# A change to a kernel

A Trainium2 kernel in raw Bass. Each change is traced through the code before it is run; then its result is given, and at the end why.

## The inputs

From the reference program:

~~~python
D_MODEL = 1024
BATCH = 1
SEQ = 256
DEPTH = 2
HEAD_DIM = 64
NSA_HEADS = 6
NSA_KV_GROUPS = 2
NSA_REP = NSA_HEADS // NSA_KV_GROUPS
N_BRANCH = 3
CMP_LEN = 32
CMP_STRIDE = 16
CMP_HIDDEN = 2 * HEAD_DIM
SEL_BLOCK = 64
SEL_TOP_N = 16
WINDOW = 512
NSA_Q_BLOCK = 32
MLA_HEADS = 5
MLA_Q_RANK = 256
MLA_KV_RANK = 128
MLA_NOPE_DIM = 64
MLA_ROPE_DIM = 32
MLA_V_DIM = 64
ATTN_Q_BLOCK = 128
RET_HEADS = 5
RET_CHUNK = 128
ROPE_THETA = 500000.0
PARTIAL_ROPE_DIM = HEAD_DIM // 4
RET_THETA = 10000.0
D_FF = 4 * D_MODEL
NORM_EPS = 1e-6
NEG_INF = -1e30
FORCE_SCORE = 1e9
NSA_Q_W = NSA_HEADS * HEAD_DIM
NSA_KV_W = NSA_KV_GROUPS * HEAD_DIM
NSA_GATE_W = NSA_HEADS * N_BRANCH
MLA_OUT_W = MLA_HEADS * MLA_V_DIM
RET_W = RET_HEADS * HEAD_DIM
MIX_WIDTH = NSA_Q_W + MLA_OUT_W + RET_W
IN_SIZES = (NSA_Q_W, NSA_KV_W, NSA_KV_W, NSA_KV_W, NSA_KV_W, NSA_KV_W, NSA_KV_W, NSA_GATE_W,
            MLA_Q_RANK, MLA_KV_RANK, MLA_ROPE_DIM, RET_W, RET_W, RET_W, RET_W)
CTX_LEN = 256
def setup_inputs(seed=0):
    out = dict(first_inputs(seed))
    for name, value in second_inputs(seed + 1).items():
        if name != "x":
            out[name + "_2"] = value
    return out
def setup_inputs(seed=0):
    import zlib
    import numpy as np
    out = dict(_drawn_inputs(seed))
    spreads = {}
    factors = {'ln1_gain': 2.784,
     'cmp_pos_k': 8.0,
     'mla_q_norm': 8.0,
     'mla_kv_norm': 8.0,
     'ret_gn_gain': 6.633,
     'final_gain': 2.807,
     'ctx_2': 3.464,
     'ab_b_ada_2': 8.0,
     'ab_norm_g_2': 8.0,
     'ab_conv_b_2': 8.0,
     'ab_ln_g_2': 8.0,
     'ab_ln_b_2': 8.0,
     'ab_q_norm_g_2': 8.0,
     'ab_k_norm_g_2': 8.0,
     'cd_b_ada_2': 8.0,
     'cd_norm_g_2': 7.008,
     'cd_rpb_2': 8.0}
    for name, (base, spread) in spreads.items():
        noise = np.random.default_rng([zlib.crc32(name.encode()), seed]).standard_normal(out[name].shape)
        drawn = base * np.exp(spread * noise) if base else spread * noise
        out[name] = __import__('jax').numpy.asarray(drawn.astype(out[name].dtype))
    for name, factor in factors.items():
        out[name] = (out[name] * factor).astype(out[name].dtype)
    return out
~~~

## The kernel

This version passes the check below. Parts that the changes do not touch are left out, as marked.

~~~python
from contextlib import ExitStack, contextmanager
import numpy as np
import concourse.bass as bass
from concourse import mybir
F32 = mybir.dt.float32
F32R = mybir.dt.float32r
I32 = mybir.dt.int32
ALU = mybir.AluOpType
ACT = mybir.ActivationFunctionType
AX = mybir.AxisListType
P = 128
D = 1024
# ... lines 13 to 30 left out
NSA_H, NSA_G, NSA_R = 6, 2, 3
MLA_H, MLA_NOPE, MLA_PE, MLA_QK = 5, 64, 32, 96
RET_H = 5
# ... lines 34 to 40 left out
N_CMP = (SEQ - 32) // 16 + 1
CMP_LP = 16
ROPE_P, ROPE_M, ROPE_R = (0, 8), (8, 24), (24, 56)
ROPE_N = 56
# ... lines 45 to 58 left out
COL_GROUPS, GROUP_COLS = 4, 32
# ... lines 60 to 69 left out
        self.engine, self.done, self.n = engine, done, 0
# ... lines 71 to 74 left out
def slab_plan():
    halves, first, first_part, n_parts = [], {}, {}, 0
# ... lines 77 to 80 left out
        first[key], first_part[key] = len(halves), n_parts
# ... lines 82 to 100 left out
def build_program(nc, dram, out):
    plan, first, first_part = slab_plan()
    with ExitStack() as ctx:
        def sbuf(name, shape, dt=F32):
            return ctx.enter_context(nc.sbuf_tensor(name, shape, dt))
# ... lines 106 to 109 left out
        ident = sbuf("ident", [P, P])
# ... lines 111 to 127 left out
        banks = ctx.enter_context(nc.psum_tensor("banks", [P, 8, BANK], F32))
        half_landed = [ctx.enter_context(nc.semaphore(f"half_landed{i}")) for i in range(SLOTS)]
        half_used = ctx.enter_context(nc.semaphore("half_used"))
# ... lines 131 to 161 left out
        def split_hi(act, key, q):
# ... lines 163 to 167 left out
            nc.scalar.copy(w_hi[:, n % PARTS, :], part_source(key, q)).then_inc(hi_ready, 1)
# ... lines 169 to 177 left out
        for layer in range(DEPTH):
# ... lines 179 to 189 left out
        def part(key, q):
# ... lines 191 to 198 left out
        def adapt_products(pe, key, j, bank, signal=True):
            for h in range(2):
                i = first[key] + 2 * j + h
                w = ring[:, i % SLOTS, :].rearrange("p (k n) -> p k n", k=KC // 2)
                half_here(pe, i)
                for kk in range(KC // 2):
                    rows = slice(kk * GROUP_COLS, (kk + 1) * GROUP_COLS)
                    mm = nc.tensor.matmul(banks[rows, bank, :], cond_pad[:, h * (KC // 2) + kk, :], w[:, kk, :],
                                          start=(h == 0), stop=(h == 1))
                if signal:
                    mm.then_inc(half_used, 1)
        def keep_adapted(act, key, j, bank, rows):
            act.wait_ge(half_used, first[key] + 2 * j + 2)
            return nc.scalar.copy(rows, banks[:, bank, :])
# ... lines 213 to 226 left out
        def keep_busy(bank, n):
            for _ in range(n):
                nc.tensor.matmul(banks[:, bank, 0:P], ident[:], ident[:], start=True, stop=True)
# ... lines 230 to 236 left out
        def stage(*names):
            n_stages[0] += 1
            sems = [nc.alloc_semaphore(f"{n}_{n_stages[0]}") for n in names]
            yield sems
            nc.clear_and_free_semaphores(sems)
            nc.all_engine_barrier()
        def accumulate(dst, pairs):
            n = len(pairs)
            for i, (lhsT, rhs) in enumerate(pairs):
                mm = nc.tensor.matmul(dst, lhsT, rhs, start=(i == 0), stop=(i == n - 1))
            return mm
        NORM_SIGNALS = ("squares_summed", "norm_step", "norm_rstd", "scaled", "scaled_too", "x_turned", "norm_high",
                        "norm_whole", "norm_low")
        def norm_programs(signals, hidden, tiles, scales, shifts=None, spare=None, load_rest=None, power=None, gain=None,
# ... lines 251 to 300 left out
            def two_norms_on_gpsimd(pool):
                step = InOrder(pool, norm_step)
                first, second, product = rstd[:, 0:2], rstd[:, 2:4], rstd[:, 4:6]
                pool.wait_ge(raw_summed, 2)
                step(nc.gpsimd.tensor_scalar(first, sums[:, 0:2], 1.0 / D, EPS, ALU.mult, ALU.add))
                nc.gpsimd.tensor_tensor(first, first, minus_half[:, 0:2], ALU.pow).then_inc(norm_rstd, 1)
# ... lines 307 to 312 left out
                nc.gpsimd.tensor_tensor(product, first, second, ALU.mult).then_inc(norm_rstd, 1)
# ... lines 314 to 377 left out
            def turn(bank_of):
                for c in range(bank_of * shared, (bank_of + 1) * shared):
                    for n, t in enumerate(tiles):
                        src = mixed if shifts is not None else x
                        mm = nc.tensor.transpose(turned(c)[:, n * P:(n + 1) * P], src[:, t, c * P:(c + 1) * P], ident[:])
                mm.then_inc(x_turned, 1)
# ... lines 384 to 451 left out
        def transpose_groups(groups, burst, behind=None):
            key, burst_bank, rows = burst
            with stage("turned", "copied0", "copied1") as (turned, copied0, copied1), nc.Block() as block:
                @block.sync
                def _(sp):
                    load_behind(sp, key, 1)
                    if behind is not None:
                        behind(sp)
                @block.tensor
                def _(pe):
                    for g, (blocks, _) in enumerate(groups):
                        if g >= 8:
                            pe.wait_ge((copied0, copied1)[g % 2], (g - 8) // 2 + 1)
                        for j, src in enumerate(blocks):
                            w = src.shape[-1]
                            mm = nc.tensor.transpose(banks[0:w, g % 8, j * P:(j + 1) * P], src, ident[:])
                        mm.then_inc(turned, 1)
                    if burst_bank < len(groups):
                        pe.wait_ge((copied0, copied1)[burst_bank % 2], burst_bank // 2 + 1)
                    adapt_products(pe, key, 0, burst_bank)
                @block.vector
                def _(dve):
                    for g, (_, copies) in enumerate(groups):
                        if g % 2 == 0:
                            dve.wait_ge(turned, g + 1)
                            for copy in copies:
                                last = copy(nc.vector, banks[:, g % 8, :])
                            last.then_inc(copied0, 1)
                @block.scalar
                def _(act):
                    for g, (_, copies) in enumerate(groups):
                        if g % 2 == 1:
                            act.wait_ge(turned, g + 1)
                            for copy in copies:
                                last = copy(nc.scalar, banks[:, g % 8, :])
                            last.then_inc(copied1, 1)
                    keep_adapted(act, key, 0, burst_bank, rows)
        def copy_out(engine, dst, src, scale=None, bias=None):
# ... lines 490 to 527 left out
        def ctx_chunks(signals, hidden, at, scale, shift, spare):
# ... lines 529 to 532 left out
            def turn():
                for c in range(KC):
                    for t in (2, 3):
                        mm = nc.tensor.transpose(chunk(c)[:, (t - 2) * P:(t - 1) * P],
                                                 mixed[:, t, c * P:(c + 1) * P], ident[:])
                    if c % 2 == 1:
                        mm.then_inc(ctx_turned, 1)
# ... lines 540 to 561 left out
        def project_features(key, hidden, fgT, qT, kT, v_rows, silu_z, fourier_y, tables, load_bias, mask_bias, norm_of,
# ... lines 563 to 568 left out
            with stage("evacuated", "bias_here", "tables_here", "gates_here", "tanh_ready", "channels_ready",
# ... lines 570 to 573 left out
                    nc.sbuf_tensor("cd_whole", [P, 2, SEQ], F32) as spare, \
                    nc.sbuf_tensor("tanh_z", [P, 4, SEQ], F32) as tanh_z, nc.Block() as block:
# ... lines 576 to 629 left out
                def _(act):
                    norm["scalar"](act)
                    def copy_products(s):
# ... lines 633 to 645 left out
                        if s >= Z:
                            if s > Z:
                                act.wait_ge(evacuated, Z + 1)
                            nc.scalar.activation(z_half(tanh_z, s), z_banks(s), ACT.Tanh,
                                                 scale=0.5).then_inc(tanh_ready, 1)
# ... lines 651 to 670 left out
                def _(dve):
                    norm["vector"](dve)
                    def gate(s):
                        dve.wait_ge(tanh_ready, s - Z + 1)
# ... lines 675 to 777 left out
        def attend(units, buffers, aside=None, aside_scalar=None):
            probs, probsT, nmax, total, inverse = buffers
            n_units = len(units)
            S, T, O = 0, 4, 6
            TURN, VALUES, WEIGH = 2, 4, 5
            SUMS = 6
            with stage("scores_ready", "max_ready", "probs_ready", "probs_turned",
# ... lines 785 to 789 left out
                def _(pe):
# ... lines 791 to 801 left out
                    def turn(i):
                        pe.wait_ge(probs_ready, i + 1)
                        if i >= 2:
                            pe.wait_ge(turned_copied, i - 1)
                        for c in range(units[i]["width"] // P):
                            mm = nc.tensor.transpose(banks[:, T + i % 2, c * P:(c + 1) * P],
                                                     probs[:, i % 3, c * P:(c + 1) * P], ident[:])
                        mm.then_inc(probs_turned, 1)
# ... lines 810 to 828 left out
                def _(dve):
                    noted = [0]
                    def note(instruction):
                        noted[0] += 1
                        instruction.then_inc(dve_step, 1)
                        return noted[0]
                    def step_both(i, w):
# ... lines 836 to 848 left out
                        if gates is not None:
                            dve.wait_ge(dve_step, inverted)
# ... lines 851 to 855 left out
                        if done is not None:
                            dve.wait_ge(dve_step, inverted)
# ... lines 858 to 862 left out
                    def row_max(i, unit, src, r):
# ... lines 864 to 868 left out
                        if m < n:
                            so_far = nmax[:, i % SUMS, r + 1:r + 2]
                            dve.wait_ge(dve_step, note(nc.vector.tensor_reduce(so_far, src[:, c0 + m:c0 + n], AX.X,
# ... lines 872 to 880 left out
                def _(act):
# ... lines 882 to 893 left out
                    def copy_turned(i):
# ... lines 895 to 898 left out
                        nc.scalar.copy(probsT[:, i % 2, 0:w], banks[:, T + i % 2, 0:w]).then_inc(turned_copied, 1)
# ... lines 900 to 906 left out
        def attend_turned(units, buffers, finish_vector, finish_scalar):
# ... lines 908 to 910 left out
            S, T = 0, 4
            TURN, VALUES, SCALE = 3, 5, 2
            SUMS = 6
            with stage("scores_ready", "max_ready", "probs_ready", "scaled", "probs_turned", "turned_copied",
# ... lines 915 to 918 left out
                def _(pe):
# ... lines 920 to 930 left out
                    def turn(i):
                        pe.wait_ge(scaled, i + 1)
                        if i >= 2:
                            pe.wait_ge(turned_copied, i - 1)
                        for c in range(units[i]["width"] // P):
                            mm = nc.tensor.transpose(banks[:, T + i % 2, c * P:(c + 1) * P],
                                                     probs[:, i % HELD, c * P:(c + 1) * P], ident[:])
                        mm.then_inc(probs_turned, 1)
# ... lines 939 to 954 left out
                    for i in range(n_units + VALUES + 1):
                        if i % 2 == 1 and i + 1 < n_units:
                            scores(i + 1)
                            if i == 1:
                                keep_busy(T + 1, 8)
                        if TURN <= i < n_units + TURN:
                            turn(i - TURN)
                        if i % 2 == 1 and 0 <= i - VALUES < n_units:
                            values(i - VALUES)
                    keep_busy(0, 6)
                @block.vector
                def _(dve):
                    noted = [0]
                    def note(instruction):
                        noted[0] += 1
                        instruction.then_inc(dve_step, 1)
# ... lines 971 to 977 left out
                    def row_max(i, src, r):
# ... lines 979 to 983 left out
                        if m < n:
                            so_far = nmax[:, i % SUMS, r + 1:r + 2]
                            dve.wait_ge(dve_step, note(nc.vector.tensor_reduce(so_far, src[:, c0 + m:c0 + n], AX.X,
# ... lines 987 to 993 left out
                    def scale(w):
                        for r, (_, _, c0, n, _, _, _) in enumerate(units[w]["rows"]):
# ... lines 996 to 998 left out
                    for i in range(n_units + VALUES + 4):
# ... lines 1000 to 1004 left out
                        if 0 <= w < n_units:
                            dve.wait_ge(dve_step, inverted)
# ... lines 1007 to 1009 left out
                def _(act):
                    def exponential(i):
# ... lines 1012 to 1017 left out
                        for r, (_, _, c0, n, _, _, _) in enumerate(units[i]["rows"]):
# ... lines 1019 to 1022 left out
                    def copy_turned(i):
# ... lines 1024 to 1027 left out
                        nc.scalar.copy(probsT[:, i % TURNED, 0:w], banks[:, T + i % 2, 0:w]).then_inc(turned_copied, 1)
# ... lines 1029 to 1036 left out
        def rope_steps(dve, step, v, cos, sin, half, temps):
            T, H = v.shape[1], v.shape[2]
            shape = [P, T, H, half]
            c = cos.unsqueeze(2).broadcast_to(shape)
            s = sin.unsqueeze(2).broadcast_to(shape)
# ... lines 1042 to 1052 left out
        def first_block():
            with ExitStack() as local:
                def sb(name, shape, dt=F32):
                    return local.enter_context(nc.sbuf_tensor(name, shape, dt))
# ... lines 1057 to 1060 left out
                gn_gain = sb("gn_gain", [P, RET_H * HD])
                cosT, sinT = sb("cosT", [P, TT, ROPE_N]), sb("sinT", [P, TT, ROPE_N])
                nmax, total, inverse = (sb(n, [P, 6, 2]) for n in ("nmax", "total", "inverse"))
                k2 = sb("k2", [P, 2, NSA_G, P])
                flat = sb("flat", [P, 2, CMP_LP, GROUP_COLS])
                kcT, head_mask = sb("kcT", [P, NSA_G * N_CMP]), sb("head_mask", [NSA_H * N_CMP, NSA_H])
                vc = mixed[0:NSA_H * N_CMP, 2, SEQ:D].rearrange("p (g n) -> p g n", g=NSA_G)
                branch = sb("branch", [P, 2, TT * 18])
                decay = sb("decay", [P, RET_H, 3 * P])
                scratch = mixed[:, 2:4, :].rearrange("p a b -> p (a b)")
                def mixers(layer, sb2, proj, qn, kvn, pos_of):
                    fT = sb2("fT", [P, 11, SEQ])
                    mqT, mkT = (sb2(n, [MLA_QK, MLA_H, SEQ]) for n in ("mqT", "mkT"))
                    mla_q, mla_k = (sb2(n, [P, TT, MLA_H * MLA_QK]) for n in ("mla_q", "mla_k"))
                    mla_v = sb2("mla_v", [P, TT, MLA_H * HD])
                    latents = sb2("latents", [P, 3, SEQ])
# ... lines 1077 to 1084 stand in the diff
                        for h0 in range(0, MLA_H, 2):
                            hs = range(h0, min(h0 + 2, MLA_H))
                            blocks = [src[:, t, h * MLA_QK:(h + 1) * MLA_QK] for h in hs for t in range(TT)]
                            n = len(blocks) * P
                            def copy(engine, bank, dst=dst, h0=h0, hs=hs, n=n, scale=scale):
                                return copy_out(engine, dst[:, h0:h0 + len(hs), :],
                                                bank[0:MLA_QK, 0:n].rearrange("p (h s) -> p h s", h=len(hs)),
                                                scale)
                            groups.append((blocks, [copy]))
                    compress_and_retain(layer, proj, fT, kcT, vc, cmp_add, cmp_keep, branch, decay, four, groups)
                    units = []
                    for b, v0 in enumerate((VSLC0, VWIN0)):
                        for pair in range(3):
                            for g in range(NSA_G):
                                lanes = slice(g * HD, (g + 1) * HD)
                                units.append(causal_unit(
                                    fT[lanes, pair, :], fT[lanes, 9 + b, :],
# ... lines 1102 to 1105 left out
                    for h in range(MLA_H):
                        units.append(causal_unit(
                            mqT[:, h, :], mkT[:, h, :], [mla_v[:, t, h * HD:(h + 1) * HD] for t in range(TT)],
# ... lines 1109 to 1127 left out
                with nc.Block() as block:
                    @block.sync
                    def _(sp):
                        for t in range(TT):
                            sp.dma_start(x[:, t, :], dram["x"][:, t, :]).then_inc(x_here, 16)
                        sp.dma_start(ident[:], dram["ident"]).then_inc(tables_here, 16)
                        sp.dma_start(feats[:], dram["feats"]).then_inc(tables_here, 16)
                    @block.gpsimd
                    def _(pool):
                        nc.gpsimd.memset(minus_half[:], -0.5)
                        nc.gpsimd.memset(flat[:], 0.0)
                        nc.gpsimd.memset(kcT[:], 0.0)
# ... lines 1140 to 1149 left out
                def find_angles(dve, step, angles_ready):
# ... lines 1151 to 1162 left out
                    for part in (hi, 2 * np.pi - hi):
                        step(nc.vector.scalar_tensor_tensor(out=ang, in0=turns, scalar=-part, in1=ang,
# ... lines 1165 to 1174 left out
                    nc.vector.tensor_reduce(select[:], ident[:].rearrange("p (j n) -> p n j", j=COL_GROUPS),
                                            AX.X, ALU.add)
                    nc.vector.tensor_reduce(head_mask[:], ident[0:NSA_H * N_CMP, 0:NSA_H * N_CMP].rearrange(
# ... lines 1178 to 1183 left out
                for layer in range(DEPTH):
                    f = feats[:, layer, :]
                    ln1, ln2, qn, kvn = f[:, 0:8], f[:, 8:16], f[:, 16:18], f[:, 18:19]
                    pos_of = (f[:, 19:35], f[:, 35:51])
                    with scope(layer) as sb2:
                        proj = sb2("proj", [P, TT, N_IN + 14])
                        with scope(layer) as sb3:
                            hidden = [sb3(n, [P, KC, SEQ], F32R) for n in ("h_hi", "h_lo")]
                            widths = [min(BANK, N_IN - i * BANK) for i in range(W_IN_SLABS)]
                            project_and_prepare(layer, hidden, widths, proj, sb3("turning", [P, 4, 640]), cosT, sinT,
                                                gn_gain, branch, find_angles, (ang, quarter), ((0, 1), [ln1]),
                                                None if layer else load_rest)
                        mixers(layer, sb2, proj, qn, kvn, pos_of)
# ... lines 1197 to 1207 left out
        def scope(layer):
            with ExitStack() as local:
                yield lambda name, shape, dt=F32: local.enter_context(nc.sbuf_tensor(f"{name}_{layer}", shape, dt))
# ... lines 1211 to 1224 left out
        def project_and_prepare(layer, hidden, widths, proj, four, cosT, sinT, gn_gain, branch, find_angles,
                                angles, norm_of, load_rest):
            key, n_slabs = ("w_in", layer), len(widths)
            temps = [four[:, i, :] for i in range(4)]
            with stage("evacuated", "dve_step", "pool_step", "sums_ready", "rstd_ready", "tanh_ready", "gain_here",
                       "cond_tanh", "angles_ready", "angles_turned", "tile_done", *NORM_SIGNALS) as (
                    evacuated, dve_step, pool_step, sums_ready, rstd_ready, tanh_ready, gain_here, cond_tanh,
# ... lines 1232 to 1234 left out
                def _(sp):
                    norm["sync"](sp)
                    sp.dma_start(gn_gain[:], dram["gn_gain"][layer:layer + 1, :].broadcast_to([P, RET_H * HD])
# ... lines 1238 to 1242 left out
                def _(pe):
# ... lines 1244 to 1249 left out
                    keep_busy(7, 8)
                @block.scalar
                def _(act):
# ... lines 1253 to 1264 left out
                    for q in range(4 * n_slabs):
                        split_own(split_hi, act, key, q)
                        if layer == 0 and q == 10:
                            act.wait_ge(angles_ready, 1)
                            nc.scalar.activation(sinT[:], angles[0], ACT.Sin)
                            nc.scalar.activation(cosT[:], angles[1], ACT.Sin).then_inc(angles_turned, 1)
# ... lines 1271 to 1273 left out
                        if q == 14:
                            act.wait_ge(evacuated, GATE0 // BANK + 1)
                            nc.scalar.activation(branch[:, 1, :].rearrange("p (t n) -> p t n", t=TT),
                                                 proj[:, :, GATE0:GATE0 + 18], ACT.Tanh, scale=0.5).then_inc(tanh_ready, 1)
# ... lines 1278 to 1287 left out
                def _(dve):
                    norm["vector"](dve)
                    step = InOrder(dve, dve_step)
                    sq = four[:, 0, :]
                    def rotate(c0, n, d, table):
# ... lines 1293 to 1295 left out
                        return rope_steps(dve, step, view, cosT[:, :, a:b], sinT[:, :, a:b], b - a, temps)
                    def preparation():
# ... lines 1298 to 1312 left out
                        dve.wait_ge(tanh_ready, 1)
# ... lines 1314 to 1320 left out
                                yield
                        yield from rotate(RK0, RET_H, HD, ROPE_R)
                    more = preparation()
                    angle_steps = find_angles(dve, step, angles_ready) if layer == 0 else iter(())
                    for q in range(4 * n_slabs):
                        split_own(split_lo, dve, key, q)
                        advance(angle_steps, 0 if q < 4 else 2)
                        advance(more, 0 if q < 11 else 1 if q < 17 else 0 if q < 18 else 3)
                    advance(more)
        def adapted(i):
# ... lines 1331 to 1337 stand in the diff
                if scales[0] == scales[1]:
                    return [lambda engine, bank: copy_out(engine, fT[:, b:b + 2, :],
                                                          bank.rearrange("p (b s) -> p b s", b=2), scales[0])]
                return [lambda engine, bank, i=i: copy_out(engine, fT[:, b + i, :], bank[:, i * SEQ:(i + 1) * SEQ],
                                                           scales[i]) for i in range(2)]
            q_scale = -HD ** -0.5
            order = [Q0, Q0 + P, Q0 + 2 * P, KSLC0, KWIN0, RQ0, RQ0 + P, RK0, RK0 + P]
            order[3:5] = []
            groups = [(cols(order[b], P) + cols(order[b + 1], P), to_fT(b, scales))
                      for b, scales in ((0, (q_scale, q_scale)), (2, (q_scale, None)), (4, (None, None)))]
            groups.append((cols(KSLC0, P) + cols(KWIN0, P), to_fT(9)))
            groups.append((cols(order[6], P), [lambda engine, bank: copy_out(engine, fT[:, 6, :], bank[:, 0:SEQ])]))
            groups.append((cols(RQ0 + 2 * P, HD) + cols(RK0 + 2 * P, HD), [
                lambda engine, bank: copy_out(engine, fT[0:HD, 7:9, :],
                                              bank[0:HD, :].rearrange("p (b s) -> p b s", b=2))]))
            def pair_up(kv, g, parity):
                def copy(engine, bank):
                    src = bank[g * HD:(g + 1) * HD, kv * SEQ:(kv + 1) * SEQ].rearrange("p (m e) -> p m e", e=2)
                    return copy_out(engine, k2[parity * HD:(parity + 1) * HD, kv, g, :], src[:, :, parity])
                return copy
            groups.append((cols(KCMP0, P) + cols(VCMP0, P),
                           [pair_up(kv, g, e) for kv in range(2) for g in range(NSA_G) for e in range(2)]))
            def latent(dst, c0, scale):
                return lambda engine, bank: copy_out(engine, dst, bank[:, c0:c0 + SEQ], scale)
# ... lines 1362 to 1369 stand in the diff
            small = ring[:, h_small % SLOTS, :]
            NC2 = NSA_G * N_CMP
            temps = [four[:, i, :] for i in range(4)]
            inner, tanh, gelu = (four[:, i, 256:256 + 2 * NC2] for i in range(3))
# ... lines 1374 to 1396 stand in the diff
                        for lp in range(CMP_LP):
                            j = lp % COL_GROUPS
                            mm = nc.tensor.matmul(banks[j * GROUP_COLS:(j + 1) * GROUP_COLS, 0, kv * P:(kv + 1) * P],
# ... lines 1400 to 1417 stand in the diff
                    for g in range(NSA_G):
                        nc.tensor.matmul(banks[g * HD:(g + 1) * HD, 0, 384:384 + N_CMP], small[:, W2K0:W2K0 + HD],
                                         gelu[:, g * N_CMP:(g + 1) * N_CMP], start=True, stop=True)
                    for g in range(NSA_G):
                        pe.wait_ge(gelu_ready, g + 2)
                        mm = nc.tensor.matmul(banks[0:NSA_H * N_CMP, 0, g * HD:(g + 1) * HD],
                                              gelu_each[:, g * NSA_H * N_CMP:(g + 1) * NSA_H * N_CMP],
                                              small[:, W2V0:W2V0 + HD], start=True, stop=True)
# ... lines 1426 to 1436 stand in the diff
                            l = slice(half * 8, half * 8 + 8)
                            last = nc.vector.tensor_tensor(
                                flat[:, kv, l, 0:NC2].rearrange("p l (g n) -> p l g n", g=NSA_G),
                                tok[:, :, :, half:half + N_CMP],
                                pos_of[kv][:, l].unsqueeze(2).unsqueeze(3).broadcast_to(
                                    [P, 8, NSA_G, N_CMP]), ALU.add)
                    last.then_inc(flat_ready, 1)
                    dve.wait_ge(ret_tanh_ready, 1)
                    ret_tanh, ret_gate = scratch_ret(), proj[:, 0:TT, RG0:RG0 + RET_H * HD]
                    step(nc.vector.tensor_scalar(ret_tanh, ret_tanh, 0.5, 0.5, ALU.mult, ALU.add))
                    step(nc.vector.tensor_tensor(ret_gate, ret_gate, ret_tanh, ALU.mult))
                    nc.vector.tensor_tensor(ret_gate, ret_gate, gn_gain[:].unsqueeze(1).broadcast_to(
                        [P, TT, RET_H * HD]), ALU.mult)
                    k4 = mla_k.rearrange("p t (h d) -> p t h d", h=MLA_H)
                    for t in range(TT):
                        nc.vector.tensor_copy(k4[:, t, :, MLA_NOPE:MLA_QK],
                                              proj[:, t, KPE0:KPE0 + MLA_PE].unsqueeze(1).broadcast_to(
                                                  [P, MLA_H, MLA_PE]))
# ... lines 1455 to 1465 left out
                    dve.wait_ge(hidden_ready, 1)
# ... lines 1467 to 1469 left out
                    nc.vector.scalar_tensor_tensor(out=inner, in0=inner, scalar=1.0, in1=gelu,
                                                   op0=ALU.add, op1=ALU.mult).then_inc(inner_ready, 1)
                    dve.wait_ge(tanh_ready, 1)
                    nc.vector.scalar_tensor_tensor(out=gelu[:, 0:NC2], in0=tanh[:, 0:NC2], scalar=1.0, in1=gelu[:, 0:NC2],
                                                   op0=ALU.add, op1=ALU.mult).then_inc(gelu_ready, 1)
                    for g in range(NSA_G):
                        here, shape = slice(NC2 + g * N_CMP, NC2 + (g + 1) * N_CMP), [P, NSA_H, N_CMP]
                        nc.vector.scalar_tensor_tensor(
                            out=gelu_each[:, g * NSA_H * N_CMP:(g + 1) * NSA_H * N_CMP].rearrange("p (i n) -> p i n", i=NSA_H),
                            in0=tanh[:, here].unsqueeze(1).broadcast_to(shape), scalar=1.0,
                            in1=gelu[:, here].unsqueeze(1).broadcast_to(shape), op0=ALU.add,
                            op1=ALU.mult).then_inc(gelu_ready, 1)
                    dve.wait_ge(act_copied, 1)
                    q4 = mla_q.rearrange("p t (h d) -> p t h d", h=MLA_H)
                    a, b = ROPE_M
                    rope(dve, step, q4[:, :, :, MLA_NOPE:MLA_QK], cosT[:, :, a:b], sinT[:, :, a:b], b - a, temps)
                    dve.wait_ge(cmp_ready, 1)
                    for g in range(NSA_G):
                        lanes = slice(g * HD, (g + 1) * HD)
                        nc.vector.tensor_scalar(kcT[lanes, g * N_CMP:(g + 1) * N_CMP], banks[lanes, 0, 384:384 + N_CMP],
                                                -0.5, None, ALU.mult)
                    for g in range(NSA_G):
                        rows, shape = NSA_H * N_CMP, [NSA_H * N_CMP, NSA_H, HD]
                        nc.vector.scalar_tensor_tensor(
                            out=vc[:, g, :].rearrange("p (i d) -> p i d", i=NSA_H),
                            in0=banks[0:rows, 0, g * HD:(g + 1) * HD].unsqueeze(1).broadcast_to(shape), scalar=0.5,
# ... lines 1496 to 1518 stand in the diff
            jobs = [(t, pair) for t in range(TT) for pair in range(3)]
            s, p = (four[:, i, 3 * P:3 * P + N * N_CMP].rearrange("p (j n) -> p j n", j=N) for i in range(2))
            pT = mixed[0:NG, 2, 0:NSA_G * P]
            s4 = s.rearrange("p (t a) n -> p t a n", t=TT)
            p4 = p.rearrange("p (t a) n -> p t a n", t=TT)
            by_group = four[:, 0, 3 * P:3 * P + N * N_CMP]
            SCORES, TURNED, VALUES = 0, 7, 3
            HEADS = (0, 6, 7)
            heads = [(fT[0:HD, 3, :], fT[0:HD, 5, :]), (fT[HD:P, 3, :], fT[HD:P, 5, :]),
                     (fT[0:HD, 4, :], fT[0:HD, 6, :]), (fT[HD:P, 4, :], fT[HD:P, 6, :]),
                     (fT[0:HD, 7, :], fT[0:HD, 8, :])]
            NR, W = TT * RET_H, RET_H * HD
            sq = four[:, 2, :].rearrange("p (t n) -> p t n", t=TT)
            kept_sums = sums[:, 40:40 + NR]
            ADA, ADA_TURNED = 6, 5
            ada_key = ("ada_mix", layer)
            def faded_of(h):
                return four[:, h, 0:3 * P] if h < 4 else mixed[:, 3, BANK:BANK + 3 * P]
# ... lines 1537 to 1543 left out
            with stage("cmp_scores", "dve_step", "shifted", "exp_ready", "probs_ready", "probs_turned", "probs_copied",
                       "cmp_values", "ret_scores", "faded_ready", "ret_values", "squared", "sums_ready", "rstd_ready",
                       "pool_step", "kept", "turned", "heads_turned", "heads_copied") as (
                    cmp_scores, dve_step, shifted, exp_ready, probs_ready, probs_turned, probs_copied,
                    cmp_values, ret_scores, faded_ready, ret_values, squared, sums_ready, rstd_ready,
                    pool_step, kept, turned, heads_turned, heads_copied), nc.Block() as block:
                @block.sync
                def _(sp):
                    load_behind(sp, ada_key, 1)
# ... lines 1553 to 1555 left out
                def _(pe):
# ... lines 1557 to 1561 left out
                    def values_of(h):
# ... lines 1563 to 1566 left out
                        accumulate(retained(1)[:, h * HD:(h + 1) * HD],
                                   [(f[:, P:2 * P], v[0]), (f[:, 2 * P:3 * P], v[1])]).then_inc(ret_values, 1)
                    def turn_heads(g):
                        if g >= 3:
                            pe.wait_ge(heads_copied, g - 2)
                        for j, src in enumerate(groups[g][0]):
                            mm = nc.tensor.transpose(banks[0:src.shape[-1], HEADS[g % 3], j * P:(j + 1) * P], src, ident[:])
                        mm.then_inc(heads_turned, 1)
                    scores_of(0)
                    for j, (t, pair) in enumerate(jobs):
                        mm = nc.tensor.matmul(banks[:, SCORES, j * NSA_G * N_CMP:(j + 1) * NSA_G * N_CMP],
                                              fT[:, pair, t * P:(t + 1) * P], kcT[:], start=True, stop=True)
# ... lines 1579 to 1581 left out
                    adapt_products(pe, ada_key, 0, ADA)
# ... lines 1583 to 1585 left out
                    for g in range(NSA_G):
                        mm = nc.tensor.transpose(banks[0:NG, TURNED, g * P:(g + 1) * P], by_group[:, g * NG:(g + 1) * NG], ident[:])
                    mm.then_inc(probs_turned, 1)
                    turn_heads(0)
                    pe.wait_ge(kept, 1)
                    turn_heads(1)
                    pe.wait_ge(probs_copied, 1)
                    for g in range(NSA_G):
                        mm = nc.tensor.matmul(banks[:, VALUES + g, 0:NSA_H * HD], pT[:, g * P:(g + 1) * P], vc[:, g, :],
                                              start=True, stop=True)
                    mm.then_inc(cmp_values, 1)
                    turn_conditions(adapted(1), banks[:, ADA_TURNED, 0:16])
                    turn_heads(2)
                    turn_conditions(adapted(2), banks[:, ADA_TURNED, 16:32]).then_inc(turned, 1)
                    for g in range(3, len(groups)):
                        turn_heads(g)
                @block.vector
                def _(dve):
                    step = InOrder(dve, dve_step)
# ... lines 1605 to 1651 left out
                def _(act):
                    act.wait_ge(shifted, 1)
                    nc.scalar.activation(p, s, ACT.Exp).then_inc(exp_ready, 1)
                    keep_adapted(act, ada_key, 0, ADA, adapted(2)).then_inc(kept, 1)
# ... lines 1656 to 1658 left out
                    for g, (_, copies) in enumerate(groups):
                        act.wait_ge(heads_turned, g + 1)
                        for copy in copies:
                            last = copy(nc.scalar, banks[:, HEADS[g % 3], :])
                        last.then_inc(heads_copied, 1)
# ... lines 1664 to 1705 left out
        def feed_forward(layer, sb2, hidden, norm_of, ctx_hidden):
# ... lines 1707 to 1716 left out
            with stage("relu_ready", "square_ready", "high_ready", "u_ready", "tile_done", "weights_here", "weights_half",
# ... lines 1718 to 1787 left out
                def _(act):
                    norm["scalar"](act)
                    def activate(i, g):
# ... lines 1791 to 1795 left out
                        nc.scalar.copy(u_hi[:, g % 2, :, :], square[:]).then_inc(high_ready, 1)
                    def ctx_tanh_of(s):
# ... lines 1798 to 1800 left out
                        nc.scalar.activation(ctx_tanh[:], banks[:, 2 * s + 1, :], ACT.Tanh,
                                             scale=0.5).then_inc(tanh_ready, 1)
# ... lines 1803 to 1820 left out
                def _(dve):
# ... lines 1822 to 1828 left out
                    def ctx_gate(s):
                        dve.wait_ge(tanh_ready, s + 1)
# ... lines 1831 to 1869 left out
        def final_norm(gain_dram, store):
            with stage("gain_here", "squares_summed", "pool_step", "rstd_ready", "normed") as (
                    gain_here, squares_summed, pool_step, rstd_ready, normed), \
                    nc.sbuf_tensor(f"gain_{store}", [P, D], F32) as gain_rows, nc.Block() as block:
# ... lines 1874 to 1906 left out
        def second_block():
            with ExitStack() as local:
                def sb(name, shape, dt=F32):
                    return local.enter_context(nc.sbuf_tensor(name, shape, dt))
# ... lines 1911 to 1973 left out
                with scope("cd") as sb2:
# ... lines 1975 to 2034 left out
                    def finish_scalar(act, i, y_ready, high_ready):
                        if i == 3:
                            nc.scalar.copy(y_hi[:, 0:4, :], y_fourier).then_inc(high_ready, 1)
                        k = (i - 10) // 4
                        if i % 4 == 2 and 0 <= k < D_HEADS // 2:
                            act.wait_ge(y_ready, k + 1)
                            nc.scalar.copy(y_hi[:, 4 + k, :], y_attend[:, k, :]).then_inc(high_ready, 1)
# ... lines 2042 to 2079 left out
        def project_and_convolve(key, hidden, proj, uT, conv_w, conv_b, head_gains, axial, norm_of, ctx_norm):
# ... lines 2081 to 2083 left out
            H = B_HEADS + B_KV
            HEADS_A_PART = 8
            squares_in_order = [t * H + h for heads in (range(B_HEADS), range(B_HEADS, H)) for t in range(4) for h in heads]
            with stage("evacuated", "tanh_ready", "glu_ready", "zeroed", "tap_done", "weights_here", "weights_half",
# ... lines 2088 to 2090 left out
                    nc.sbuf_tensor("ab_whole", [P, 2, SEQ], F32) as spare, \
                    nc.sbuf_tensor("ab_tanh", [P, 2 * SEQ], F32) as tanh, \
                    nc.sbuf_tensor("ab_squares", [P, HD], F32) as squares, nc.Block() as block:
# ... lines 2094 to 2131 left out
                def _(act):
                    norm["scalar"](act)
                    def find_tanh(s):
# ... lines 2135 to 2137 left out
                        nc.scalar.activation(tanh[:], banks[:, 4 * s + 1, :], ACT.Tanh, scale=0.5).then_inc(tanh_ready, 1)
# ... lines 2139 to 2164 left out
                def _(dve):
                    norm["vector"](dve)
                    def gate(s):
                        dve.wait_ge(tanh_ready, s + 1)
# ... lines 2169 to 2196 left out
        def prepare_axial_heads(proj, gains, axial, flat, cd_rows):
            H = B_HEADS + B_KV
            qk = proj[:, :, AB_Q0:AB_Q0 + H * HD].rearrange("p t (h d) -> p t h d", h=H)
            temps = [flat[:, i * 640:(i + 1) * 640] for i in range(4)]
            with stage("dve_step", "rows_ready", "rows_scaled", "kept", "turned") as (
# ... lines 2202 to 2206 left out
                def _(pe):
# ... lines 2208 to 2210 left out
                    for j in range(2):
                        pe.wait_ge(kept, j + 1)
                        turn_conditions(cd_rows[:, j, :], banks[:, 6 + j, :]).then_inc(turned, 1)
                def apply_gains(tiles):
                    T = tiles.stop - tiles.start
# ... lines 2216 to 2221 left out
                def _(act):
# ... lines 2223 to 2228 left out
                    for j in range(2):
                        keep_adapted(act, "cd_heads", j, 4 + j, cd_rows[:, j, :]).then_inc(kept, 1)
# ... lines 2231 to 2244 left out
        def finish_conv_and_gate(proj, ln_rows, tanh_y, cd_row, cd_rows):
            y = mixed[:, :, 0:BANK]
            stats, mv = sums[:, 48:72], sums[:, 72:80]
            with stage("rows_here", "turned_back", "stats_ready", "pool_step", "rstd_ready",
# ... lines 2249 to 2257 left out
                def _(pe):
# ... lines 2259 to 2267 left out
                    for j in range(3):
                        pe.wait_ge(kept, j + 1)
# ... lines 2270 to 2274 left out
                def _(act):
                    for j in range(3):
                        keep_adapted(act, "cd_conv", j, 4 + j, cd_rows[:, j, :]).then_inc(kept, 1)
# ... lines 2278 to 2441 left out
~~~

## The check

Each version is built for the chip and then run in the instruction-level simulator with its race detector on. The run must end, and the outputs must be finite and agree with the reference within bounds. A version can fail by a data race, a semaphore race, a deadlock, NaN or inf, wrong values, a read of memory that it has not written, or a refusal by the build. The simulator fills memory that was never written with NaN and refuses most reads of bytes that still belong to an earlier tile. The race detector takes semaphore waits and drains, with what follows from them, as order. Queue order serves between TensorE's matmuls and transposes, except in the row-tile case below; on another engine it does not order a compute instruction's write after an earlier compute instruction's read, whatever the distance. It also counts as data races, when nothing orders them, two engines on one PSUM bank and 32-partition quadrant, reads included; two matmuls from different row tiles of one tiling mode into one bank and quadrant; and two Pool instructions in which different Q7 cores both read or both write the same 16 partitions, the cores being counted from each operand's start partition. A wait on an engine's compute instruction covers its earlier compute instructions. Most reads of SBUF or PSUM bytes last written under another tensor's name are refused, padding included.

## Change 1, to the kernel above

~~~diff
--- before.py
+++ after.py
@@ -1077,8 +1077,7 @@
                     probs, probsT = sb2("probs", [P, 3, 3 * P]), sb2("probsT", [P, 2, 3 * P])
                     four = sb2("four", [P, 4, 640])
                     temps = [four[:, i, :] for i in range(4)]
-                    transpose_heads(layer, proj, fT, k2, latents, qn, kvn)
-                    small_products(layer, proj, latents, k2, flat, pos_of, kcT, vc, mla_q, mla_k, mla_v,
+                    small_products(layer, turned_heads(proj, fT, k2, latents, qn, kvn), proj, latents, k2, flat, pos_of, kcT, vc, mla_q, mla_k, mla_v,
                                    cosT, sinT, four, gn_gain, head_mask)
                     groups = []
                     for src, dst, scale in ((mla_q, mqT, -MLA_QK ** -0.5), (mla_k, mkT, None)):
@@ -1331,7 +1330,7 @@
             return ada_rows[:, i * BANK:(i + 1) * BANK]
         def scratch_ret():
             return mixed[:, 0:TT, 704:704 + RET_H * HD]
-        def transpose_heads(layer, proj, fT, k2, latents, qn, kvn):
+        def turned_heads(proj, fT, k2, latents, qn, kvn):
             def cols(c0, w):
                 return [proj[:, t, c0:c0 + w] for t in range(TT)]
             def to_fT(b, scales=(None, None)):
@@ -1362,8 +1361,8 @@
             groups.append((cols(CQ0, P) + cols(CQ0 + P, P),
                            [latent(latents[:, 0, :], 0, qn[:, 0:1]), latent(latents[:, 1, :], SEQ, qn[:, 1:2])]))
             groups.append((cols(CKV0, P), [latent(latents[:, 2, :], 0, kvn)]))
-            transpose_groups(groups, (("ada_turn", layer), 1, adapted(0)))
-        def small_products(layer, proj, latents, k2, flat, pos_of, kcT, vc, mla_q, mla_k, mla_v, cosT, sinT, four, gn_gain,
+            return groups
+        def small_products(layer, turning, proj, latents, k2, flat, pos_of, kcT, vc, mla_q, mla_k, mla_v, cosT, sinT, four, gn_gain,
                            head_mask):
             h_w1, h_small = [first[name, layer] for name in ("cmp_k", "cmp_v")], first["small", layer]
             w1 = [ring[:, h % SLOTS, :].rearrange("p (l h) -> p l h", l=CMP_LP) for h in h_w1]
@@ -1374,23 +1373,42 @@
             partial = four[:, 3, 256:256 + 2 * P].rearrange("p (v h) -> p v h", v=2)
             hidden = banks[:, 0, 256:256 + 2 * NC2]
             gelu_each = four[:, 3, 256:256 + NSA_G * NSA_H * N_CMP]
-            with stage("dve_step", "flat_ready", "partial_ready", "hidden_ready", "inner_ready", "tanh_ready",
+            TOKENS, LATENTS = 6, (7, 8)
+            ada_key = ("ada_turn", layer)
+            with stage("latents_turned", "latents_here", "tokens_turned", "heads_turned", "heads_copied",
+                       "kept", "dve_step", "flat_ready", "partial_ready", "hidden_ready", "inner_ready", "tanh_ready",
                        "gelu_ready", "q_ready", "kv_ready", "cmp_ready", "act_copied", "ret_tanh_ready", "turned",
                        "ada_ready") as (
+                    latents_turned, latents_here, tokens_turned, heads_turned, heads_copied, kept,
                     dve_step, flat_ready, partial_ready, hidden_ready, inner_ready, tanh_ready, gelu_ready, q_ready,
                     kv_ready, cmp_ready, act_copied, ret_tanh_ready, turned, ada_ready), nc.Block() as block:
                 @block.sync
                 def _(sp):
-                    for i in range(first["cmp_k", layer], first["ada_mix", layer]):
+                    for i in range(first["ada_turn", layer], first["ada_mix", layer]):
                         load_half(sp, i + SLOTS)
                 @block.tensor
                 def _(pe):
+                    def turn(g, bank):
+                        for j, src in enumerate(turning[g][0]):
+                            mm = nc.tensor.transpose(banks[0:src.shape[-1], bank, j * P:(j + 1) * P], src, ident[:])
+                        return mm
+                    def turn_heads(g):
+                        if g >= 2:
+                            pe.wait_ge(heads_copied, g - 1)
+                        turn(g, 5 + g % 2).then_inc(heads_turned, 1)
+                    for bank, g in enumerate(LATENTS):
+                        turn(g, bank).then_inc(latents_turned, 1)
+                    turn(TOKENS, 2).then_inc(tokens_turned, 1)
+                    adapt_products(pe, ada_key, 0, 7)
                     half_here(pe, h_small)
+                    pe.wait_ge(latents_here, 2)
                     for t in range(TT):
-                        mm = accumulate(banks[:, 1 + t, 0:480],
+                        mm = accumulate(banks[:, 3 + t, 0:480],
                                         [(latents[:, c, t * P:(t + 1) * P],
                                           small[:, UQ0 + c * 480:UQ0 + (c + 1) * 480]) for c in range(2)])
                     mm.then_inc(q_ready, 1)
+                    turn_heads(0)
+                    turn_heads(1)
                     pe.wait_ge(flat_ready, 1)
                     for kv in range(2):
                         half_here(pe, h_w1[kv])
@@ -1400,18 +1418,24 @@
                                                   flat[:, kv, lp, :], w1[kv][:, lp, :],
                                                   start=lp < COL_GROUPS, stop=lp >= CMP_LP - COL_GROUPS)
                         mm.then_inc(half_used, 1)
+                    pe.wait_ge(act_copied, 1)
                     for t in range(TT):
                         for part in range(2):
-                            mm = nc.tensor.matmul(banks[:, 3 + 2 * part + t, 0:320], latents[:, 2, t * P:(t + 1) * P],
+                            mm = nc.tensor.matmul(banks[:, 1 + 2 * part + t, 0:320], latents[:, 2, t * P:(t + 1) * P],
                                                   small[:, UKV0 + part * 320:UKV0 + (part + 1) * 320],
                                                   start=True, stop=True)
                     mm.then_inc(kv_ready, 1)
+                    turn_heads(2)
+                    turn_heads(3)
+                    pe.wait_ge(kept, 1)
                     turn_conditions(adapted(0), banks[:, 7, :]).then_inc(turned, 1)
                     pe.wait_ge(partial_ready, 1)
                     for kv in range(2):
                         mm = nc.tensor.matmul(hidden[:, kv * NC2:(kv + 1) * NC2], partial[:, kv, :], select[:, 0:NC2],
                                               start=True, stop=True)
                     mm.then_inc(hidden_ready, 1)
+                    turn_heads(4)
+                    turn_heads(5)
                     pe.wait_ge(ada_ready, 1)
                     adapt_products(pe, ("ada_small", layer), 0, 7, signal=False)
                     pe.wait_ge(gelu_ready, 1)
@@ -1426,11 +1450,13 @@
                     mm.then_inc(cmp_ready, 1)
                     pe.wait_ge(cmp_ready, 1)
                     pe.sem_inc(half_used, 3)
-                    pe.wait_ge(act_copied, 1)
-                    keep_busy(1, 5)
                 @block.vector
                 def _(dve):
                     step = InOrder(dve, dve_step)
+                    dve.wait_ge(tokens_turned, 1)
+                    for copy in turning[TOKENS][1]:
+                        last = copy(nc.vector, banks[:, 2, :])
+                    step(last)
                     for kv in range(2):
                         tok = k2[:, kv, :, :].rearrange("p g (m e) -> p e g m", e=8)
                         for half in range(2):
@@ -1496,23 +1522,40 @@
                             in1=head_mask[:].unsqueeze(2).broadcast_to(shape), op0=ALU.mult, op1=ALU.mult)
                 @block.scalar
                 def _(act):
+                    def copy_heads(g):
+                        act.wait_ge(heads_turned, g + 1)
+                        for copy in turning[g][1]:
+                            last = copy(nc.scalar, banks[:, 5 + g % 2, :])
+                        last.then_inc(heads_copied, 1)
+                    for bank, g in enumerate(LATENTS):
+                        act.wait_ge(latents_turned, bank + 1)
+                        for copy in turning[g][1]:
+                            last = copy(nc.scalar, banks[:, bank, :])
+                        last.then_inc(latents_here, 1)
                     nc.scalar.activation(scratch_ret(), proj[:, 0:TT, RG0:RG0 + RET_H * HD], ACT.Tanh,
                                          scale=0.5).then_inc(ret_tanh_ready, 1)
+                    keep_adapted(act, ada_key, 0, 7, adapted(0)).then_inc(kept, 1)
                     act.wait_ge(q_ready, 1)
                     for t in range(TT):
-                        last = nc.scalar.copy(mla_q[:, t, :], banks[:, 1 + t, 0:480])
+                        last = nc.scalar.copy(mla_q[:, t, :], banks[:, 3 + t, 0:480])
                     last.then_inc(act_copied, 1)
+                    copy_heads(0)
+                    copy_heads(1)
                     act.wait_ge(half_used, h_w1[1] + 1)
                     nc.scalar.copy(partial, banks[:, 0, 0:2 * P].rearrange("p (v h) -> p v h", v=2)).then_inc(
                         partial_ready, 1)
                     act.wait_ge(kv_ready, 1)
                     for t in range(TT):
                         nc.scalar.copy(mla_k[:, t, :].rearrange("p (h d) -> p h d", h=MLA_H)[:, :, 0:MLA_NOPE],
-                                       banks[:, 3 + t, 0:320].rearrange("p (h d) -> p h d", h=MLA_H))
+                                       banks[:, 1 + t, 0:320].rearrange("p (h d) -> p h d", h=MLA_H))
+                    copy_heads(2)
+                    copy_heads(3)
                     act.wait_ge(inner_ready, 1)
                     nc.scalar.activation(tanh, inner, ACT.Tanh, scale=float(np.sqrt(2 / np.pi))).then_inc(tanh_ready, 1)
                     for t in range(TT):
-                        nc.scalar.copy(mla_v[:, t, :], banks[:, 5 + t, 0:320])
+                        nc.scalar.copy(mla_v[:, t, :], banks[:, 3 + t, 0:320])
+                    copy_heads(4)
+                    copy_heads(5)
                     keep_adapted(act, ("ada_small", layer), 0, 7, adapted(1))
         def compress_and_retain(layer, proj, fT, kcT, vc, cmp_add, cmp_keep, branch, decay, four, groups):
             N, NG = NSA_H * TT, NSA_H * N_CMP
~~~

### Trace

1. Hunks in order.
- Call site: `transpose_heads(...)` is dropped. `turned_heads(...)` now passes its groups into `small_products`.
- Builder: it returns `groups` instead of running `transpose_groups` with burst `ada_turn`, bank 1, `adapted(0)`.
- Stage: six new semaphores. `TOKENS, LATENTS = 6, (7, 8)`. The sync loop starts at `first["ada_turn", layer]`.
- PE: latents go to banks 0 and 1, tokens to bank 2, ada_turn to bank 7, q to banks 3 and 4 (was 1 and 2), kv to banks 1 to 4 (was 3 to 6), and heads to banks 5 and 6. The `act_copied` wait moves up, and `keep_busy(1, 5)` is gone.
- DVE: token copies into `k2` come first.
- ACT: latent copies, `keep_adapted`, `copy_heads` at three places, and new bank numbers.

2. Do the indices name the right groups? The list holds 0, 1, 2 from the `b` loop, 3 = KSLC/KWIN, 4 = `order[6]`, 5 = the two HD-wide ones, 6 = KCMP/VCMP, 7 = CQ and 8 = CKV. So 6 is tokens, 7 and 8 are latents, and heads 0 to 5 are all turned by the PE and copied by ACT. No group is missed. The closures bind `b`, `scales`, `g` and `parity` through function arguments or defaults, so late calls are right.

3. Semaphore names against the tuple: six new names, then `dve_step` to `ada_ready`, in the same order on both sides. That is 20, like the projection stage (11 plus 9 `NORM_SIGNALS`).

4. Latents. PE writes bank 0 (4 blocks, 512 columns) with `latents_turned` = 1, then bank 1 (256 columns) with 2. ACT waits 1, reads bank 0 twice and increments `latents_here`; it waits 2, reads bank 1 and increments again. While ACT reads bank 0, the PE writes banks 1, 2 and 7. The q matmuls read `latents` after `pe.wait_ge(latents_here, 2)`. The kv matmuls read chunk 2 later still. Ordered.

5. Can ACT take group 8, formerly an even (vector) group? It calls `copy_out` with a `[P,1]` scale, as group 7 did on the scalar engine. Group 0 has a float scale with a 3-D view; the MLA copies use that form, and the parity rule of `transpose_groups` sends some of them to ACT. PSUM reads by ACT are legal.

6. Tokens. PE writes bank 2 and `tokens_turned` = 1; DVE waits on it, issues eight copies into `k2`, then `step(last)`. The flat additions read `k2` afterwards. Does `step` really wait? The body of `InOrder` is left out, but the same call orders `ret_tanh` before `ret_gate`. A wait on the last copy covers the other seven. Copies between partition halves have one tensor input, so there is no two-input quadrant question.

7. Bank 2 is rewritten by kv at t=1, part 0. What orders that after DVE's reads? `pe.wait_ge(flat_ready, 1)` precedes it on the PE, and `last.then_inc(flat_ready, 1)` is a DVE instruction after the copies. Bank 1 is covered by `latents_here`. Banks 3 and 4 (part 1) are covered by `pe.wait_ge(act_copied, 1)`, incremented by the second q copy. Indices agree: k part `1 + t`, v part `3 + t`.

8. Bank 0 gets the cmp products after ACT's latent reads, closed by `latents_here` 2. ACT's `partial` copy waits `half_used` at `h_w1[1] + 1`; the PE next touches bank 0 at `hidden`, after `partial_ready`. Later `gelu_ready` comes from DVE, after its reads of `hidden`. Starts: each row group j starts once per kv, and the kv=0 sums are finished by then, so cleared bits harm nothing.

9. Heads, trips.
- g=0: no wait, bank 5, `heads_turned` 1. g=1: bank 6, 2.
- g=2: waits `heads_copied` ≥ 1, which is the copy of g=0, also bank 5. g=3: waits 2, the copy of g=1, bank 6.
- g=5: waits 4, the copy of g=3, bank 6.
ACT reads `5 + g % 2` after `heads_turned` ≥ g+1. The same pairing holds throughout, and nobody else uses banks 5 and 6 now.

10. Bank 7. `adapt_products` writes four row groups; ACT waits `half_used` ≥ first+2, copies, and gives `kept`. The PE waits `kept` before `turn_conditions(adapted(0), banks[:, 7, :])`, which covers both the row data and the bank. `ada_small` writes bank 7 after `ada_ready`. The DVE lines that read the turned result are left out; their handshake is unchanged.

11. Ring counts. PE increments: ada_turn 2, cmp_k 1, cmp_v 1, then `sem_inc(half_used, 3)` for small and ada_small. All come from the PE in plan order, with the last after `cmp_ready`. The sync loop takes over the two loads that `load_behind` issued. ada_turn is consumed before `half_here(pe, h_small)`, exactly as when it was its own stage, so small's arrival needs no new release.

12. Could the three queues form a cycle?
- PE up to q needs ACT's latent copies only.
- ACT: tanh, `kept` (needs ada_turn), q copy, heads 0 and 1 (issued by the PE before `flat_ready`), `half_used`, partial.
- `flat_ready` needs tokens only.
- PE kv, heads 2 and 3: needs `heads_copied` 1 and 2, given before ACT's `half_used` wait.
- ACT: k copies, heads 2 and 3, then `inner_ready`, which needs `hidden_ready`, issued by the PE before heads 4.
- PE heads 4 and 5 need `heads_copied` 3 and 4, given before ACT's `inner_ready` wait.
- `gelu_ready` needs `tanh_ready`, before ACT's heads 4 and 5. The final `keep_adapted` needs the PE's last increment, which depends on nothing after it.
No cycle in the printed lines.

13. Do late transposes read `proj` that is rewritten meanwhile? The visible DVE write is `ret_gate`, columns RG0 onward; the transposed columns are Q, RQ, RK, KSLC, KWIN, CMP, CQ and CKV. KPE is only read. Lines 1455 to 1465 are left out; a write there to transposed columns cannot be excluded, but nothing printed shows one. `fT` is first read in the next stage, behind the block end and barrier.

14. Removed waits: the old `act_copied` wait at the tail protected only bank 1 for `keep_busy`; both are gone. `mla_v` reads banks 3 and 4 after `kv_ready`, and no later PE write reaches them in this stage.

15. Forecast: a pass. The riskiest new access is the kv product into bank 2 against DVE's token reads, closed by `pe.wait_ge(flat_ready, 1)`. What remains is the unseen DVE section between the KPE copy and `hidden_ready`.

Verdict before the run: it passes the check (chance of passing: 87 in 100).

### Result

The version passed the check. It also gave the right result on a Trainium2 chip.

## Why change 1 passed

A near version failed with a data race:

~~~text
PsumBankConflict: PSUM bank conflict (core 0): Activation READ(banks) and the earlier PE WRITE(banks) both use PSUM bank 7, partitions 0-31, and nothing orders them: the earlier instruction is PE instruction #421 and engine Activation is only synchronized with PE instructions through #418.
Prior Instruction I-935 :  PE Matmult out=[dt.float32@banks_set+3584:[[4096, 128], [1, 128]]] in=[dt.float32@ident_set:[[128, 128], [1, 128]], dt.float32@ident_set:[[128, 128], [1, 128]]] start_tensor_calc=True stop_tensor_calc=True tile_size=(128, 128) tile_position=(0, 0) 
[cut]
~~~

From that version to this one:

~~~diff
--- before.py
+++ after.py
@@ -1451,5 +1451,4 @@
                     pe.wait_ge(cmp_ready, 1)
                     pe.sem_inc(half_used, 3)
-                    keep_busy(7, 3)
                 @block.vector
                 def _(dve):
~~~

The easiest place to break was the last use of bank 7. `adapt_products(pe, ("ada_small", layer), 0, 7, signal=False)` fills it. ACT then reads it through `keep_adapted(act, ("ada_small", layer), 0, 7, adapted(1))`, which waits only on `half_used`. That wait is met by `pe.sem_inc(half_used, 3)`, which stands behind `pe.wait_ge(cmp_ready, 1)`. The wait covers the earlier matmuls, `ada_small` among them. The version holds because PE issues nothing after that increment, so no PE write can meet ACT's read.

The near version had `keep_busy(7, 3)` after the increment. Its message names a PE Matmult with `ident` as both operands and 128 columns at offset 3584, which is 7 × 512, so bank 7. That is `keep_busy`'s shape. ACT was synchronized only through #418, and the write was #421. The message does not name the ACT instruction; likely it is the final `keep_adapted`. In the passing kernel before the change the tail was `keep_busy(1, 5)`, on another bank and behind `pe.wait_ge(act_copied, 1)`, after ACT's reads of bank 1.

The message gives the rule, and the PSUM page of the Trainium skill supports it: two engines on one bank and quadrant need order. The near version on a chip: not run.

The trace in hindsight. The forecast was right. Steps 7 to 12 carry it, closing the reused banks and the cycle question. Step 14 comes nearest to the near version's fault: it clears the removed `keep_busy` for bank 1, but no step asks what orders the final ACT read of bank 7 after the increment.

Step 5 is false in "the parity rule of `transpose_groups` sends some of them to ACT". The MLA groups go to `compress_and_retain`, whose ACT loop copies every group.

Step 6 rested on the left-out body of `InOrder`, step 11 on that of `load_behind`, and steps 13 and 15 on left-out DVE lines. The pass settles these doubts for the simulator; the chip gave the right result as well.

To carry over. When filler matmuls or a tail of PE work are added or moved, check the bank they write against every read released by any PE increment before them, since such an increment orders nothing issued after it.
